# A change to a kernel

A Trainium2 kernel in Tile. Each change is traced through the code before it is run; then its result is given, and at the end why.

## The inputs

From the reference program:

~~~python
D_MODEL = 1024
BATCH = 1
SEQ = 256
DEPTH = 4
N_MEM = 256
HEAD_DIM = 64
N_MIX_HEADS = 12
MIX_WIDTH = N_MIX_HEADS * HEAD_DIM
N_MEM_HEADS = 4
MEM_WIDTH = N_MEM_HEADS * HEAD_DIM
D_FF = 2816
CHUNK = 128
BLOCK_Q = 128
ROPE_THETA = 10000.0
DILATED_GROUPS = ((128, 1), (512, 4), (2048, 16))
HEADS_PER_DIL_GROUP = N_MIX_HEADS // len(DILATED_GROUPS)
DIL_OUT_WIDTH = HEADS_PER_DIL_GROUP * HEAD_DIM
RMS_EPS = 1e-6
LN_EPS = 1e-5
NEG_INF = -1e30
ATTN_SCALE = HEAD_DIM ** -0.5
MAX_POS_OFFSET = 1024
N_NORMS = 6
N_A = (DEPTH + 2) // 3
N_B = (DEPTH + 1) // 3
N_C = DEPTH // 3
A_IN = 2 * MIX_WIDTH + MEM_WIDTH
A_OUT = MIX_WIDTH + MEM_WIDTH
B_IN = 3 * MIX_WIDTH + MEM_WIDTH
B_OUT = DIL_OUT_WIDTH + MEM_WIDTH
C_IN = 3 * MIX_WIDTH + N_MIX_HEADS + MEM_WIDTH
C_OUT = MIX_WIDTH + MEM_WIDTH
kernel_name = 'hybrid_interleaved_gmlp_dilated_fox_macaron'
_drawn_inputs = setup_inputs
def setup_inputs(seed: int = 0) -> dict:
    key = jax.random.key(seed)
    ks = jax.random.split(key, 20)
    f32 = jnp.float32
    def dense(k, shape, fan_in):
        return jax.random.normal(k, shape, f32) * fan_in ** -0.5
    def gain(k, shape):
        return 1.0 + 0.02 * jax.random.normal(k, shape, f32)
    x = jax.random.normal(ks[0], (BATCH, SEQ, D_MODEL), f32)
    mem = jax.random.normal(ks[1], (BATCH, N_MEM, D_MODEL), f32)
    offset = jax.random.randint(ks[2], (BATCH, 1), 0, MAX_POS_OFFSET, dtype=jnp.int32)
    positions = (offset + jnp.arange(SEQ, dtype=jnp.int32)[None, :]).astype(jnp.int32)
    return {
        'x': x,
        'mem': mem,
        'positions': positions,
        'norm_g': gain(ks[3], (DEPTH, N_NORMS, D_MODEL)),
        'mem_norm_g': gain(ks[4], (DEPTH, D_MODEL)),
        'w_mem_kv': dense(ks[5], (DEPTH, D_MODEL, 2 * MEM_WIDTH), D_MODEL),
        'ffn_w_gate_up': dense(ks[6], (DEPTH, 2, D_MODEL, 2 * D_FF), D_MODEL),
        'ffn_w_down': dense(ks[7], (DEPTH, 2, D_FF, D_MODEL), D_FF),
        'a_w_in': dense(ks[8], (N_A, D_MODEL, A_IN), D_MODEL),
        'a_spatial_w': dense(ks[9], (N_A, N_MIX_HEADS, CHUNK, CHUNK), CHUNK),
        'a_spatial_b': gain(ks[10], (N_A, N_MIX_HEADS, CHUNK)),
        'a_v_norm_g': gain(ks[11], (N_A, MIX_WIDTH)),
        'a_w_out': dense(ks[12], (N_A, A_OUT, D_MODEL), A_OUT),
        'b_w_in': dense(ks[13], (N_B, D_MODEL, B_IN), D_MODEL),
        'b_w_out': dense(ks[14], (N_B, B_OUT, D_MODEL), B_OUT),
        'c_w_in': dense(ks[15], (N_C, D_MODEL, C_IN), D_MODEL),
        'c_forget_bias': jax.random.uniform(ks[16], (N_C, N_MIX_HEADS), f32, 1.0, 5.0),
        'c_w_out': dense(ks[17], (N_C, C_OUT, D_MODEL), C_OUT),
    }
def setup_inputs(seed=0):
    import zlib
    import numpy as np
    out = dict(_drawn_inputs(seed))
    spreads = {}
    factors = {'mem_norm_g': 7.029, 'a_spatial_b': 3.575, 'a_v_norm_g': 5.807}
    for name, (base, spread) in spreads.items():
        noise = np.random.default_rng([zlib.crc32(name.encode()), seed]).standard_normal(out[name].shape)
        drawn = base * np.exp(spread * noise) if base else spread * noise
        out[name] = __import__('jax').numpy.asarray(drawn.astype(out[name].dtype))
    for name, factor in factors.items():
        out[name] = (out[name] * factor).astype(out[name].dtype)
    return out
~~~

## The kernel

This version passes the check below. Parts that the changes do not touch are left out, as marked.

~~~python
from collections import deque
from contextlib import ExitStack
import numpy as np
import concourse.bass as bass
import concourse.tile as tile
from concourse import mybir
from concourse._compat import with_exitstack
F32 = mybir.dt.float32
F32R = mybir.dt.float32r
I32 = mybir.dt.int32
BF16 = mybir.dt.bfloat16
AF = mybir.ActivationFunctionType
ALU = mybir.AluOpType
AX = mybir.AxisListType
P = 128
SEQ = 256
D = 1024
KD = D // P
DFF = 2816
NF = DFF // P
DEPTH = 4
NH = 12
HD = 64
MIX = NH * HD
MEMW = 256
EPS = 1e-6
LN_EPS = 1e-5
BIG = 1e30
RING = 10
RAW = 3
HELD = 8
GRP = 4
def pairs(*cols):
    return tuple((c, c + P) for c in cols)
MIX_GROUPS = {
# ... lines 36 to 40 left out
MIX_COLS = {
# ... lines 42 to 45 left out
N_OUT = {0: 8, 1: 4, 2: 8}
SETS = 6
SEVEN = (2, 4)
FILL = {1: (2, 2), 3: (1, 1)}
QUADS = 8
# ... lines 51 to 53 left out
    def fill(n):
        nonlocal nd, order
        order += [("D", l, f, nd + i) for i in range(n)]
        nd += n
# ... lines 58 to 67 left out
def quads(l, f, s):
    return [("Q", l, f, s, q, h) for q in (0, 2, 1, 3) for h in range(2)]
def group_units(width):
    per = min(1024 // width, 8) if width != 384 else 2
    k = 0
    while k < KD:
        n = min(per, KD - k)
        yield k, n
        k += n
def group_width(rng):
    return sum(b - a for a, b in rng)
def mem_units(l):
    return [("K", l, 0), ("K", l, 1), ("V", l, 0), ("V", l, 1)]
# ... lines 81 to 97 left out
def load_order():
    order = []
    for key in plan():
        if key[0] != "S":
            order.append(key)
        elif key[4:] == (0, 0):
            order += quads(*key[1:4])
    return order
def unit_shape(key):
    if key[0] in ("g", "u", "e", "S", "Q"):
        return 2, 512
    if key[0] == "V":
        return 4, 256
    if key[0] == "R":
        return key[4], group_width(MIX_GROUPS[key[1] % 3][key[2]])
    if key[0] in ("C", "K"):
        return 8, 128
    return 1, 1024
# ... lines 116 to 118 left out
    def rows(w, k, n):
        return w[k * P:(k + n) * P].reshape(n, P, -1).transpose(1, 0, 2)
# ... lines 121 to 168 left out
class Trunk:
    def __init__(self, ctx, tc, io):
        self.ctx, self.tc, self.nc, self.io = ctx, tc, tc.nc, io
        pool = lambda name, bufs=1, **kw: ctx.enter_context(tc.tile_pool(name=name, bufs=bufs, **kw))
        self.const = pool("const")
        self.wp = pool("wp")
        self.main = pool("main")
        self.small = pool("small", 4)
        self.ps = pool("ps", space=bass.MemoryType.PSUM)
# ... lines 178 to 189 left out
        self.bg = deque()
# ... lines 191 to 193 left out
    def rot(self, *shape):
        t = self.ps.tile([P, 512], F32, tag="rot", name="rot", bufs=4)
        return t
    def acc(self):
        return self.ps.tile([P, 1024], F32, tag="acc", name="acc", bufs=2)
    def fetch(self, out, key):
        a, b = unit_shape(key)
        o = self.offs[key]
        self.nc.sync.dma_start(out=out, in_=self.io["w"][o:o + P * a * b].rearrange("(p n) -> p n", p=P))
    def load_next(self):
        if self.loaded == len(self.raw_order):
            return
        key = self.raw_order[self.loaded]
        a, b = unit_shape(key)
        t = self.wp.tile([P, 1024], F32, tag="raw", name="raw", bufs=RAW)
        self.fetch(t[:, :a * b], key)
        self.raws.append((t, a * b))
        self.loaded += 1
    def new_quad(self, fp, l, f, s):
        self.quad = [None] * 4
        self.quad_pool = fp
        self.quad_set = (l, f, s)
        self.quad_loads = deque(quads(l, f, s))
    def load_quad(self):
        key = self.quad_loads.popleft()
        q, h = key[4:]
        if h == 0:
            pool, tag = ((self.main, "rows"), (self.main, "mgh"), (self.main, "mgl"), (self.quad_pool, "q22"))[q]
            self.quad[q] = pool.tile([P, 2, 1024], F32, tag=tag, name="quad")
        self.fetch(self.quad[q][:, h, :], key)
    def quads_for(self, key):
        if self.quad is None or self.quad_set != key[1:4]:
            return None
        return max(0, len(self.quad_loads) - (QUADS - (2 * min(key[4], 3) + key[5] + 1)))
    def can_split(self):
        key = self.plan[self.split_n]
        return key[0] != "S" or self.quads_for(key) == 0
    def operand(self, op, h):
        b11, b12, b21, b22 = (t if t is None else t[:, h, :] for t in self.quad)
        add = lambda x, y: self.nc.vector.tensor_tensor(out=x, in0=x, in1=y, op=ALU.add)
        if op == 2:
            add(b11, b12)
        elif op == 3:
            add(b11, b22)
        elif op == 4:
            add(b12, b22)
        elif op == 5:
            add(b21, b11)
        return (b11, b21, b11, b11, b12, b21, b22)[op]
    def split_next(self):
        key = self.plan[self.split_n]
        hi = self.wp.tile([P, 1024], F32R, tag="hi", name="hi", bufs=RING)
        lo = self.wp.tile([P, 1024], F32R, tag="lo", name="lo", bufs=RING)
# ... lines 247 to 256 left out
    def pump(self, lag=1, most=2):
        while most and self.split_n < len(self.plan) and self.split_n < self.released + RING - lag and self.can_split():
            self.split_next()
            most -= 1
    def split(self, hi, lo, src):
        self.nc.scalar.activation(out=hi, in_=src, func=AF.Copy)
        self.nc.vector.tensor_tensor(out=lo, in0=src, in1=hi.bitcast(F32), op=ALU.subtract)
    def take(self, *key):
        assert self.plan[self.taken] == key, (self.plan[self.taken], key)
        while not self.ready:
            self.split_next()
        a, b = unit_shape(key)
        self.taken += 1
        return tuple(t[:, :a * b].rearrange("p (a b) -> p a b", a=a) for t in self.ready.popleft())
    def slot(self, free=0):
        self.released += free
        if self.quad_loads:
            self.load_quad()
        if self.bg:
            self.bg.popleft()()
        self.pump()
    def flush(self, n=0):
        while len(self.bg) > n:
            self.bg.popleft()()
    def mm3(self, out, a, b, start, stop):
        mm = self.nc.tensor.matmul
        mm(out, a[0], b[0], start=start, stop=False)
        mm(out, a[0], b[1], start=False, stop=False)
        mm(out, a[1], b[0], start=False, stop=stop)
    def rows_chunk(self, out, x, k, t, w, kk, start, stop):
        lh = tuple(v[:, k, t * P:(t + 1) * P] for v in x)
        self.mm3(out, lh, tuple(v[:, kk, :] for v in w), start, stop)
    def cols_unit(self, out, x, w):
        for k in range(KD):
            self.mm3(out, tuple(v[:, k, :] for v in w), tuple(v[:, k, :] for v in x), k == 0, k == KD - 1)
    def rsqrt(self, out, ss, eps_tile):
        g = self.nc.gpsimd
        g.tensor_tensor(out=out, in0=ss, in1=eps_tile, op=ALU.add)
        g.tensor_tensor(out=out, in0=out, in1=self.neghalf, op=ALU.pow)
    def gain(self, l, n, tag):
        t = self.main.tile([P, D], F32, tag=tag, name=tag)
        self.nc.sync.dma_start(out=t, in_=self.io["norm_g"][l, n].partition_broadcast(P))
        return t
    def ln_stages(self, st, t, ps, post_scale, post_eps, gpost, gpre):
# ... lines 301 to 303 left out
        junk = lambda: self.main.tile([P, D], BF16, tag="junk", name="junk")
        ss = self.small.tile([P, 1], F32, tag="ss", name="ss", bufs=8)
        r = self.small.tile([P, 1], F32, tag="r", name="r", bufs=8)
        ss2 = self.small.tile([P, 1], F32, tag="ss2", name="ss2", bufs=8)
        r2 = self.small.tile([P, 1], F32, tag="r2", name="r2")
        x = self.x[t]
        def rows():
            if st["rows"] is None:
                st["rows"] = self.main.tile([P, 2, D], F32, tag="rows", name="rows")
            return st["rows"][:, t, :]
        def s1():
            nc.scalar.activation(out=junk(), in_=ps, func=AF.Square, scale=post_scale, accum_out=ss)
            nc.vector.tensor_tensor(out=rows(), in0=ps, in1=gpost, op=ALU.mult)
            self.rsqrt(r, ss, post_eps)
        def s2():
            nc.vector.scalar_tensor_tensor(out=x, in0=rows(), scalar=r, in1=x, op0=ALU.mult, op1=ALU.add)
        def s3():
            nc.scalar.activation(out=junk(), in_=x, func=AF.Square, scale=1 / 32, accum_out=ss2)
            self.rsqrt(r2, ss2, self.eps1)
        def s4():
            nc.vector.scalar_tensor_tensor(out=rows(), in0=x, scalar=r2, in1=gpre, op0=ALU.mult, op1=ALU.mult)
        out = []
        if ps is not None:
# ... lines 327 to 330 left out
    def transpose_rows(self, rows, xt, t, n=KD, keep=None):
        nc = self.nc
        for k0 in range(0, n, 4):
            ps = self.rot()
            for k in range(k0, k0 + 4):
                nc.tensor.transpose(ps[:, (k - k0) * P:(k - k0 + 1) * P], rows[:, k * P:(k + 1) * P], self.ident)
            src = ps.rearrange("p (k t) -> p k t", k=4)
            self.split(xt[0][:, k0:k0 + 4, t * P:(t + 1) * P], xt[1][:, k0:k0 + 4, t * P:(t + 1) * P], src)
            if keep is not None:
                nc.scalar.activation(out=keep(t, k0 // 4), in_=ps, func=AF.Copy)
    def new_xt(self, a="xth", b="xtl"):
        return tuple(self.main.tile([P, KD, SEQ], F32R, tag=n, name=n) for n in (a, b))
    def boundary(self, ys, post, pre):
        st = {}
        gpost = None if post is None else post[0]
        scale, eps = (None, None) if post is None else post[1:]
        def turn(t):
            for stage in self.ln_stages(st, t, None if ys is None else ys[t], scale, eps, gpost, pre):
                stage()
        def trans(t, keep=None):
            if t == 0:
                self.xt = self.new_xt()
            self.transpose_rows(st["rows"][:, t, :], self.xt, t, keep=keep)
        self.trans = trans
        return turn
    def keep(self, t, half):
        self.xf[t, half] = self.main.tile([P, 512], F32, tag="snap", name="xf", bufs=4)
        return self.xf[t, half]
    def setup(self):
        nc, io, c = self.nc, self.io, self.const
        self.x = [c.tile([P, D], F32, name=f"x{t}") for t in range(2)]
        self.ident = c.tile([P, P], F32, name="ident")
        nc.sync.dma_start(out=self.x[0], in_=io["x"][:P, :])
        self.gpre = self.gain(0, 0, "gpre")
# ... lines 365 to 369 left out
        thin = c.tile([P, 96], F32, name="thin")
        self.neghalf, self.eps1, self.eps16 = (thin[:, i:i + 1] for i in range(3))
        self.r_mem = thin[:, 4:6]
        self.mg = thin[:, 8:8 + DEPTH * KD]
        nc.gpsimd.memset(self.neghalf, -0.5)
        nc.gpsimd.memset(self.eps1, EPS)
        nc.gpsimd.memset(self.eps16, 16 * EPS)
        turn = self.boundary(None, None, self.gpre)
        turn(0)
        self.trans(0, keep=self.keep)
        turn(1)
        self.pump(most=RING)
    def setup2(self, fp):
        nc, io, c = self.nc, self.io, self.const
        self.tri1 = c.tile([P, SEQ], F32, name="tri1")
        self.R = c.tile([P, SEQ], F32, name="R")
        def loads():
            nc.sync.dma_start(out=self.tri1, in_=io["tri1"])
            nc.sync.dma_start(out=self.mg, in_=io["mem_g"])
        def squares(t):
            m = self.main.tile([P, D], F32, tag="gpost", name="memrow")
            nc.sync.dma_start(out=m, in_=io["mem"][t * P:(t + 1) * P, :])
            ss = self.small.tile([P, 1], F32, tag="ss", name="ss", bufs=8)
            nc.scalar.activation(out=self.main.tile([P, D], BF16, tag="junk", name="junk"), in_=m, func=AF.Square,
                                 scale=1 / 32, accum_out=ss)
            self.rsqrt(self.r_mem[:, t:t + 1], ss, self.eps1)
        def inverse():
            ps = self.rot()
            for t in range(2):
                d = self.main.tile([P, SEQ], F32, tag="memraw", name="memf", bufs=2)
                nc.vector.tensor_scalar(out=d[:, :P], in0=self.ident, scalar1=self.r_mem[:, t:t + 1], scalar2=None,
                                        op0=ALU.mult)
                nc.tensor.matmul(ps[:, t * P:(t + 1) * P], self.tri1[:, P:2 * P], d[:, :P], start=True, stop=True)
            nc.vector.tensor_copy(out=self.R, in_=ps[:, :SEQ])
        return [loads, lambda: squares(0), lambda: squares(1), inverse]
    def rope_tables(self, fp):
        nc, io, c = self.nc, self.io, self.const
        self.cos = c.tile([P, 2, HD], F32, name="cos")
        self.sin = c.tile([P, 2, HD], F32, name="sin")
        H = HD // 2
        pi = self.small.tile([P, 2], I32, tag="mn", name="pi")
        rt = fp.tile([P, 256], F32, name="rt")
        pf = rt[:, 224:226]
        inv = rt[:, 192:192 + H]
        a, b, kt = (rt[:, 2 * H * i:2 * H * i + 2 * H].rearrange("p (t h) -> p t h", t=2) for i in range(3))
        parts = []
        rest = 2 * np.pi
        for bits in (8, 11, 11):
            e = np.floor(np.log2(rest)) + 1 - bits
            p = float(np.floor(rest * 2.0 ** -e) * 2.0 ** e)
            parts.append(p)
            rest -= p
        parts.append(float(np.float32(rest)))
        magic = 12582912.0
        lim = 3.1415925
        def angles():
            nc.sync.dma_start(out=pi, in_=io["pos"])
            nc.sync.dma_start(out=inv, in_=io["inv_freq"][0].partition_broadcast(P))
            nc.vector.tensor_copy(out=pf, in_=pi)
            for t in range(2):
                nc.vector.tensor_scalar(out=a[:, t], in0=inv, scalar1=pf[:, t:t + 1], scalar2=None, op0=ALU.mult)
        def reduce(dst, src, unit, shift):
            nc.vector.tensor_scalar(out=kt, in0=src, scalar1=float(np.float32(1 / (2 * np.pi * unit))),
                                    scalar2=shift, op0=ALU.mult, op1=ALU.add)
            nc.vector.tensor_scalar(out=kt, in0=kt, scalar1=magic, scalar2=None, op0=ALU.add)
            nc.vector.tensor_scalar(out=kt, in0=kt, scalar1=magic, scalar2=None, op0=ALU.subtract)
            for p in parts:
                nc.vector.scalar_tensor_tensor(out=dst, in0=kt, scalar=-p * unit, in1=src, op0=ALU.mult, op1=ALU.add)
                src = dst
        def table(tab, shift):
            if shift:
                nc.vector.tensor_scalar(out=b, in0=b, scalar1=float(np.float32(np.pi / 2)), scalar2=None, op0=ALU.add)
            nc.vector.tensor_scalar(out=b, in0=b, scalar1=lim, scalar2=-lim, op0=ALU.min, op1=ALU.max)
            nc.scalar.activation(out=tab[:, :, H:], in_=b, func=AF.Sin)
            nc.vector.tensor_scalar(out=tab[:, :, :H], in0=tab[:, :, H:], scalar1=1.0 if shift else -1.0, scalar2=None,
                                    op0=ALU.mult)
        return [angles, lambda: reduce(a, a, 4096.0, 0.0), lambda: reduce(b, a, 1.0, 0.25),
                lambda: table(self.cos, 0.25), lambda: reduce(b, a, 1.0, 0.0), lambda: table(self.sin, 0.0)]
    def ffn(self, l, f, post_next, pre_next, last=False):
        nc, tc = self.nc, self.tc
        with tc.tile_pool(name=f"ffn{l}{f}", bufs=1, reuse_waits="tile") as fp:
# ... lines 451 to 453 left out
            def silu(T, g):
                nc.scalar.activation(out=T, in_=g, func=AF.Tanh, scale=0.5)
                nc.vector.scalar_tensor_tensor(out=T, in0=T, scalar=1.0, in1=g, op0=ALU.add, op1=ALU.mult)
            def tile_T():
                return fp.tile([P, 512], F32, tag="T", name="T", bufs=4)
            def pair(w, ps, i, t):
                for kk in range(2):
                    k = 2 * i + kk
                    self.rows_chunk(ps, xt, k, t, w, kk, k == 0, k == 7)
            def turn_set(s, t):
                if t == 0:
                    if s == SETS - 1:
                        hs[s] = tuple(fp.tile([P, 2, SEQ], F32R, tag=n, name=n) for n in ("eh", "el"))
                    else:
                        hs[s] = tuple(fp.tile([P, 4, SEQ], F32R, tag=n, name=n, bufs=2) for n in ("hh", "hl"))
                n = 2 if s == SETS - 1 else 4
                ps = self.rot()
                for k in range(n):
                    nc.tensor.transpose(ps[:, k * P:(k + 1) * P], T[s][t][:, k * P:(k + 1) * P], self.ident)
                self.split(*(h[:, :n, t * P:(t + 1) * P] for h in hs[s]),
                           ps[:, :n * P].rearrange("p (k t) -> p k t", k=n))
            T = {}
            def first_set():
                T[0] = [tile_T(), tile_T()]
                held = [self.take("g", l, f, 0, i) for i in range(4)]
                for t in range(2):
                    g = self.rot()
                    for i in range(4):
                        pair(held[i], g, i, t)
                        self.slot(t)
                    silu(T[0][t], g)
                    u = self.rot()
                    if t == 0:
                        held.extend(self.take("u", l, f, 0, i) for i in range(4))
                    for i in range(4):
                        pair(held[4 + i], u, i, t)
                        self.slot(t)
                        if t == 0 and i == 2:
                            self.trans(1, keep=self.keep)
                    nc.vector.tensor_tensor(out=T[0][t], in0=T[0][t], in1=u, op=ALU.mult)
            def half(c, s, after=None):
                ps = [self.rot() for _ in range(2)]
                for i in range(4):
                    w = self.take(c, l, f, s, i)
                    for t in range(2):
                        pair(w, ps[t], i, t)
                    self.slot(1)
                    if i == 1 and after:
                        after()
                return ps
            def sums():
                x11, x12, x21, x22 = (self.xf[t, h] for t in range(2) for h in range(2))
                tt = nc.vector.tensor_tensor
                out = []
                for dst, a, b, op in ((x22, x21, x22, ALU.subtract), (x21, x11, x21, ALU.subtract),
                                      (x11, x22, x11, ALU.subtract), (x12, x12, x11, ALU.add)):
                    tt(out=dst, in0=a, in1=b, op=op)
                    y = tuple(fp.tile([P, 4, P], F32R, tag=n, name=n, bufs=4) for n in ("sh", "sl"))
                    self.split(*(v.rearrange("p a b -> p (a b)") for v in y), dst)
                    out.append(y)
                S1, S3, S2, S4 = out
                a11 = tuple(v[:, 0:4, 0:P] for v in xt)
                a12 = tuple(v[:, 4:8, 0:P] for v in xt)
                a22 = tuple(v[:, 4:8, P:] for v in xt)
                return a11, a12, S1, S2, S3, a22, S4
            def product(s, op, ps, fresh=False, after=None):
                for h in range(2):
                    w = self.take("S", l, f, s, op, h)
                    for kk in range(2):
                        a = tuple(v[:, 2 * h + kk, :] for v in left[op])
                        for i, j in ((0, 0), (0, 1), (1, 0)):
                            nc.tensor.matmul(ps, a[i], w[j][:, kk, :], start=fresh and h == kk == i == j == 0,
                                             stop=h == kk == i == 1, skip_group_check=True)
                    if h and after:
                        after()
                    self.slot(1)
            def snap(ps):
                t = self.main.tile([P, 512], F32, tag="snap", name="snap", bufs=4)
                nc.scalar.activation(out=t, in_=ps, func=AF.Copy)
                return t
            def seven(s):
                tt = nc.vector.tensor_tensor
                v = {}
                a, b, c = self.rot(), self.rot(), self.rot()
                T0, T1 = T[s]
                keep = lambda n: lambda: v.__setitem__(n, snap(a))
                product(s, 0, a, True, keep("P1"))
                def c11():
                    tt(out=v["P1"], in0=v["P1"], in1=b, op=ALU.add)
                    silu(T0, v["P1"])
                product(s, 1, b, True, c11)
                turned(s - 1)
                product(s, 2, c, True)
                product(s, 3, a, False, keep("U2"))
                fill(2)
                def c22():
                    v["U3"] = snap(a)
                    tt(out=v["U3"], in0=c, in1=v["U3"], op=ALU.subtract)
                product(s, 4, a, False, c22)
                fill(2)
                def c21():
                    silu(T1, a)
                    tt(out=T1, in0=T1, in1=v["U3"], op=ALU.mult)
                product(s, 5, a, False, c21)
                def c12():
                    tt(out=v["U2"], in0=c, in1=v["U2"], op=ALU.subtract)
                    tt(out=T0, in0=T0, in1=v["U2"], op=ALU.mult)
                product(s, 6, c, False, c12)
            first_set()
            left = sums()
            if (l, f) == (0, 0):
                self.bg.extend(self.setup2(fp) + self.rope_tables(fp))
            gn = {"pre": None}
            def gains():
                gn["post"] = self.gain(l, post_next[0], "gpost")
                if pre_next:
                    gn["pre"] = self.gain(*pre_next, "gpre")
            self.bg.append(gains)
            ys = [self.acc() for _ in range(2)]
            def hT(j, t):
                return tuple(h[:, j % 4, t * P:(t + 1) * P] for h in hs[j // 4])
            def down(j, t, w):
                a = hT(j, t)
                mm = nc.tensor.matmul
                for x, y in ((a[0], w[0]), (a[0], w[1]), (a[1], w[0])):
                    for n in range(2):
                        mm(ys[t][:, n * 512:(n + 1) * 512], x, y[:, 0, n * 512:(n + 1) * 512],
                           start=(j == 0 and x is a[0] and y is w[0]),
                           stop=(j == NF - 1 and x is a[1]))
            def fill(n):
                nonlocal nd
                for _ in range(n):
                    w = self.take("D", l, f, nd)
                    for t in range(2):
                        down(nd, t, w)
                    nd += 1
                    self.slot(1)
            def turned(s):
                turn_set(s, 0)
                turn_set(s, 1)
            for s in range(1, SETS):
                T[s] = [tile_T(), tile_T()]
                if s + 1 in SEVEN:
                    self.new_quad(fp, l, f, s + 1)
                if s in SEVEN:
                    seven(s)
                    if s == max(SEVEN) and f == 0:
                        self.bg.extend(self.mem_gained(l))
                    continue
                after = lambda s=s: turned(s - 1)
                if s == SETS - 1:
                    ps = half("e", s, after)
                    for t in range(2):
                        silu(T[s][t][:, :SEQ], ps[t][:, :SEQ])
                        nc.vector.tensor_tensor(out=T[s][t][:, :SEQ], in0=T[s][t][:, :SEQ], in1=ps[t][:, SEQ:], op=ALU.mult)
                    continue
                ps = half("g", s, after)
                for t in range(2):
                    silu(T[s][t], ps[t])
                fill(FILL[s][0])
                ps = half("u", s)
                for t in range(2):
                    nc.vector.tensor_tensor(out=T[s][t], in0=T[s][t], in1=ps[t], op=ALU.mult)
                fill(FILL[s][1])
            held = [self.take("D", l, f, j) for j in range(nd, NF)]
# ... lines 619 to 634 left out
    def mem_chunk(self, k):
        m = self.main.tile([P, SEQ], F32, tag="memraw", name="memraw", bufs=2)
        self.nc.sync.dma_start(out=m, in_=self.io["mem_t"][k * P:(k + 1) * P, :])
        return m
    def mem_gained(self, l):
        nc = self.nc
        self.memg = self.new_xt("mgh", "mgl")
        def prep(k):
            m = self.mem_chunk(k)
            g = self.mg[:, l * KD + k:l * KD + k + 1]
            hi, lo = (v[:, k, :] for v in self.memg)
            nc.scalar.activation(out=hi, in_=m, func=AF.Copy, scale=g)
            nc.vector.scalar_tensor_tensor(out=lo, in0=m, scalar=g, in1=hi.bitcast(F32), op0=ALU.mult, op1=ALU.subtract)
        return [lambda k=k: prep(k) for k in range(KD)]
    def mem_kv(self, l):
        nc = self.nc
        km = self.mp.tile([P, 2, SEQ], F32, name="km")
        vm = self.mp.tile([P, 2, SEQ], F32, name="vm")
        ps = self.rot().rearrange("p (a b) -> p a b", a=2)
        for c in range(2):
            self.cols_unit(ps[:, c, :], self.memg, self.take("K", l, c))
            self.slot(1)
        nc.vector.tensor_tensor(out=km, in0=ps, in1=self.R.unsqueeze(1).to_broadcast([P, 2, SEQ]), op=ALU.mult)
        self.trans(1)
        ps = self.rot().rearrange("p (a b) -> p a b", a=2)
# ... lines 660 to 665 left out
        for t in range(2):
            nc.scalar.activation(out=vm[:, t, :], in_=ps[:, t, :], func=AF.Copy, scale=self.r_mem[:, t:t + 1])
        return km, vm
    def take_rows(self, l, g):
        n = group_width(MIX_GROUPS[l % 3][g])
        return n, [(k, m, self.take("R", l, g, k, m)) for k, m in group_units(n)]
    def rows_pass(self, held, t, xt):
        n, units = held
        ps = self.rot()
        for k, m, w in units:
            for kk in range(m):
                self.rows_chunk(ps[:, :n], xt, k + kk, t, w, kk, k + kk == 0, k + kk == KD - 1)
            self.slot(t)
        return ps
    def in_rows(self, l, g, xt):
        n = group_width(MIX_GROUPS[l % 3][g])
        ps = [self.rot() for _ in range(2)]
        for k, m in group_units(n):
            w = self.take("R", l, g, k, m)
            for t in range(2):
                for kk in range(m):
                    self.rows_chunk(ps[t][:, :n], xt, k + kk, t, w, kk, k + kk == 0, k + kk == KD - 1)
            self.slot(1)
        return ps
    def cols_halves(self, l, c, xt, done):
        s = {}
        def half(i):
            if i == 0:
                s["ps"] = self.rot().rearrange("p (a b) -> p a b", a=2)
            self.cols_unit(s["ps"][:, i, :], xt, self.take("C", l, c + i))
            self.slot(1)
            if i == 1:
                done(s["ps"])
        return [lambda: half(0), lambda: half(1)]
    def in_cols(self, l, c, xt):
        got = []
        for f in self.cols_halves(l, c, xt, got.append):
            f()
        return got[0]
    def q_mem(self, l, c0, xt):
        qm = self.mp.tile([P, 2, SEQ], F32, name="qm")
        ps = self.in_cols(l, c0, xt)
        self.nc.scalar.activation(out=qm, in_=ps, func=AF.Copy, scale=-0.125)
        return qm
    def weigh(self, p, mn, den):
        nc = self.nc
        nc.scalar.activation(out=p, in_=p, func=AF.Exp, scale=-1.0, bias=mn, accum_out=den)
        rd = self.small.tile([P, 1], F32, tag="rd", name="rd")
        nc.vector.reciprocal(out=rd, in_=den)
        nc.vector.tensor_scalar(out=p, in0=p, scalar1=rd, scalar2=None, op0=ALU.mult)
    def turn_probs(self, blocks, dsts):
        nc = self.nc
        for b0 in range(0, len(blocks), 4):
            n = min(4, len(blocks) - b0)
            ps = self.rot()
            for i in range(n):
                nc.tensor.transpose(ps[:, i * P:(i + 1) * P], blocks[b0 + i], self.ident)
            src = ps[:, :n * P].rearrange("p (a b) -> p a b", b=P)
            if b0:
                nc.scalar.activation(out=dsts[:, b0:b0 + n, :], in_=src, func=AF.Copy)
            else:
                nc.vector.tensor_copy(out=dsts[:, b0:b0 + n, :], in_=src)
    def pair_steps(self, mp, blk, q, k, v, i, vcol, yt, soft, o, tiles, last):
        nc = self.nc
        def step(t):
# ... lines 731 to 733 left out
            def S():
                sp = self.acc().rearrange("p (e k) -> p e k", e=2)
                for e in range(2):
                    nc.tensor.matmul(sp[:, e, :w], q[e * HD:(e + 1) * HD, i, t * P:(t + 1) * P],
                                     k[e * HD:(e + 1) * HD, i, :w], start=True, stop=True)
                p = s["p"] = mp.tile([P, 2, SEQ], F32, tag="p", name="p", bufs=self.pbufs)
                soft(p, sp, i, t, w)
            def T():
                pt = s["pt"] = mp.tile([P, 4, P], F32, tag="pt", name="pt", bufs=2)
                self.turn_probs([s["p"][:, e, b * P:(b + 1) * P] for e in range(2) for b in range(nk)], pt)
            def V():
                dst = o(i, t)
                for b in range(nk):
                    for e in range(2):
                        c = vcol + (2 * i + e) * HD
                        nc.tensor.matmul(dst[e * HD:(e + 1) * HD], v[:, b, c:c + HD], s["pt"][:, e * nk + b, :],
                                         start=(b == 0), stop=(b == nk - 1))
                last(i, t)
            return S, T, V
        return [step(t) for t in range(2)]
    def mem_steps(self, mp, qm, km, vm, yt, blk):
        nc = self.nc
        ops = {}
        def soft(p, sp, i, t, w):
            mn = self.small.tile([P, 2], F32, tag="mn", name="mn")
            nc.vector.tensor_reduce(out=mn, in_=sp[:, :, :SEQ], axis=AX.X, op=ALU.min)
            den = self.small.tile([P, 2], F32, tag="md", name="md")
            rd = self.small.tile([P, 2], F32, tag="mrd", name="mrd")
            for e in range(2):
                nc.scalar.activation(out=p[:, e, :], in_=sp[:, e, :SEQ], func=AF.Exp, scale=-1.0, bias=mn[:, e:e + 1],
                                     accum_out=den[:, e:e + 1])
            nc.vector.reciprocal(out=rd, in_=den)
            for e in range(2):
                nc.vector.tensor_scalar(out=p[:, e, :], in0=p[:, e, :], scalar1=rd[:, e:e + 1], scalar2=None, op0=ALU.mult)
        def o(i, t):
            if i == 0:
                ops[t] = self.rot()[:, :2 * P].rearrange("p (a b) -> p a b", a=2)
            return ops[t][:, i, :]
        def last(i, t):
            if i == 1:
                self.split(yt[0][:, blk:blk + 2, t * P:(t + 1) * P], yt[1][:, blk:blk + 2, t * P:(t + 1) * P], ops[t])
        a, b = (self.pair_steps(mp, blk, qm, km, vm, i, 0, yt, soft, o, lambda t: 2, last) for i in range(2))
        return [a[0], b[0]], [a[1], b[1]]
    def weave(self, seq):
        for x in seq:
            if isinstance(x, tuple):
                step, part = x
                step["sto".index(part)]()
                if part == "o":
                    self.pump()
            else:
                x()
    def out_first(self, l, n, yt, post, pre):
        o = {"w": [], "y": [], "n": n, "yt": yt}
        def chain():
            o["turn"] = self.boundary(o["y"], (post, 1 / 32, self.eps1), pre)
            o["turn"](0)
        return o, [lambda j=j: self.out_step(l, o, 0, j) for j in range(n)], chain
    def out_step(self, l, o, t, j):
        if j == 0:
            o["y"].append(self.acc())
        if t == 0:
            o["w"].append(self.take("O", l, j))
        w = o["w"][j]
        a = tuple(v[:, j, t * P:(t + 1) * P] for v in o["yt"])
        for x, y in ((a[0], w[0]), (a[0], w[1]), (a[1], w[0])):
            for h in range(2):
                self.nc.tensor.matmul(o["y"][t][:, h * 512:(h + 1) * 512], x, y[:, 0, h * 512:(h + 1) * 512],
                                      start=(j == 0 and x is a[0] and y is w[0]),
                                      stop=(j == o["n"] - 1 and x is a[1]))
        self.slot(t)
    def out_rest(self, l, o):
        self.trans(0, keep=self.keep)
        for j in range(o["n"]):
            self.out_step(l, o, 1, j)
        o["turn"](1)
    def mixer(self, l, j):
        kind = "abc"[l % 3]
        self.pbufs = (3, 4, 3)[l % 3]
        with self.tc.tile_pool(name=f"mix{l}", bufs=1, reuse_waits="tile") as mp:
            self.mp = mp
            getattr(self, "mix_" + kind)(mp, l, j, self.xt)
    def gains(self, l):
        return self.gain(l, 3, "gpost"), self.gain(l, 4, "gpre")
    def mix_a(self, mp, l, j, xt):
        nc, io = self.nc, self.io
        sw = mp.tile([P, NH, P], F32, name="sw")
        nc.sync.dma_start(out=sw, in_=io["sw"][j])
        bt = mp.tile([P, 6, P], F32, name="bt")
        for e in range(2):
            nc.sync.dma_start(out=bt[e * HD:(e + 1) * HD], in_=io["sb"][j, e].partition_broadcast(HD))
        vg = mp.tile([P, MIX], F32, name="vg")
        nc.sync.dma_start(out=vg, in_=io["vg"][j].partition_broadcast(P))
        vr = mp.tile([P, 2, MIX], F32, name="vr")
        ut = mp.tile([P, 6, SEQ], F32, name="ut")
        def gelu(ps, n, dst):
            z = mp.tile([P, 512], F32, tag="z2", name="z2", bufs=2)[:, :n]
            nc.scalar.activation(out=z, in_=ps, func=AF.Square)
            nc.gpsimd.tensor_scalar(out=z, in0=z, scalar1=0.044715, scalar2=1.0, op0=ALU.mult, op1=ALU.add)
            nc.vector.tensor_tensor(out=z, in0=z, in1=ps, op=ALU.mult)
            nc.scalar.activation(out=z, in_=z, func=AF.Tanh, scale=float(np.sqrt(2 / np.pi)))
            nc.vector.scalar_tensor_tensor(out=dst, in0=z, scalar=1.0, in1=ps, op0=ALU.add, op1=ALU.mult)
        def norm(t):
            bs = self.small.tile([P, 3, 6], F32, tag="bs", name="bs", bufs=2)
            for i in range(3):
                nc.vector.bn_stats(out=bs[:, i, :], in_=vr[:, t, i * 256:(i + 1) * 256])
            mv = self.small.tile([P, 2], F32, tag="mv", name="mv", bufs=2)
            nc.vector.bn_aggr(out=mv, in_=bs)
            r = self.small.tile([P, 1], F32, tag="vr", name="vr_", bufs=4)
            nc.vector.tensor_scalar(out=r, in0=mv[:, 1:2], scalar1=4.0, scalar2=16 * LN_EPS, op0=ALU.mult, op1=ALU.add)
            nc.gpsimd.tensor_tensor(out=r, in0=r, in1=self.neghalf, op=ALU.pow)
            nc.vector.scalar_tensor_tensor(out=vr[:, t, :], in0=vr[:, t, :], scalar=mv[:, 0:1], in1=vg,
                                           op0=ALU.subtract, op1=ALU.mult)
            nc.gpsimd.tensor_scalar(out=vr[:, t, :], in0=vr[:, t, :], scalar1=r, scalar2=None, op0=ALU.mult)
        held = [self.take_rows(l, 0)]
        first = [self.rows_pass(held[0], 0, xt)]
        held.append(self.take_rows(l, 1))
        first.append(self.rows_pass(held[1], 0, xt))
        km, vm = self.mem_kv(l)
        gpost, gpre = self.gains(l)
        gelu(first[0], 512, vr[:, 0, 0:512])
        gelu(first[1][:, :256], 256, vr[:, 0, 512:768])
        a = self.rows_pass(held[0], 1, xt)
        b = self.rows_pass(held[1], 1, xt)
        gelu(a, 512, vr[:, 1, 0:512])
        gelu(b[:, :256], 256, vr[:, 1, 512:768])
        qm = self.q_mem(l, 0, xt)
        nc.gpsimd.tensor_tensor(out=sw, in0=sw, in1=self.tri1[:, :P].unsqueeze(1).to_broadcast([P, NH, P]), op=ALU.mult)
        nc.vector.tensor_scalar(out=bt, in0=bt, scalar1=0.5, scalar2=None, op0=ALU.mult)
        for t in range(2):
            norm(t)
        yt = self.new_xt("mgh", "mgl")
        def gate(i, ps):
            gelu(ps.rearrange("p a b -> p (a b)"), 512, ut[:, 2 * i:2 * i + 2, :].rearrange("p a b -> p (a b)"))
        def mixing(i):
            m = self.rot().rearrange("p (h c d) -> p h c d", h=2, c=2)
            for pr in range(2):
                for c in range(2):
                    for e in range(2):
                        h = 4 * i + 2 * pr + e
                        nc.tensor.matmul(m[e * HD:(e + 1) * HD, pr, c, :], vr[:, c, h * HD:(h + 1) * HD], sw[:, h, :],
                                         start=True, stop=True)
            g = mp.tile([P, 2, 2, P], F32, tag="z2", name="g", bufs=2)
            nc.vector.tensor_tensor(out=g, in0=m, in1=bt[:, 2 * i:2 * i + 2, :].unsqueeze(2).to_broadcast([P, 2, 2, P]),
                                    op=ALU.add)
            gf = g.rearrange("p h c d -> p (h c d)")
            nc.vector.tensor_tensor(out=gf, in0=gf, in1=ut[:, 2 * i:2 * i + 2, :].rearrange("p a b -> p (a b)"), op=ALU.mult)
            self.split(*(v[:, 2 * i:2 * i + 2, :].rearrange("p a b -> p (a b)") for v in yt), gf)
        m0, m1 = self.mem_steps(mp, qm, km, vm, yt, 6)
# ... lines 883 to 891 left out
    def mix_b(self, mp, l, j, xt):
        nc = self.nc
        mask = mp.tile([P, 3, SEQ], F32, name="mb")
        nc.sync.dma_start(out=mask, in_=self.io["mask_b"])
        qk = mp.tile([P, 12, SEQ], F32, name="qk")
        vr = mp.tile([P, 2, 2, 384], F32, name="vr")
        H = HD // 2
        def rope(ps, t):
            a = mp.tile([P, 512], F32, tag="p", name="ra", bufs=4)
            b = mp.tile([P, 512], F32, tag="p", name="rb", bufs=4)
            p3, a3, b3 = (v.rearrange("p (h d) -> p h d", d=HD) for v in (ps, a, b))
            nc.vector.tensor_tensor(out=a3, in0=p3, in1=self.cos[:, t, :].unsqueeze(1).to_broadcast([P, 8, HD]), op=ALU.mult)
            for lo, hi in ((0, H), (H, HD)):
                nc.vector.tensor_tensor(out=b3[:, :, lo:hi], in0=p3[:, :, H - lo:HD - lo],
                                        in1=self.sin[:, t, lo:hi].unsqueeze(1).to_broadcast([P, 8, H]), op=ALU.mult)
            nc.vector.tensor_tensor(out=a, in0=a, in1=b, op=ALU.add)
            return a
        def turn(c0, nq, a, t):
            ps = self.rot().rearrange("p (k c) -> p k c", k=4)
            for k in range(4):
                nc.tensor.transpose(ps[:, k, :], a[:, k * P:(k + 1) * P], self.ident)
            for c, d, f in ((0, nq, -0.125), (nq, 4, 1.0)):
                if d > c:
                    nc.scalar.activation(out=qk[:, c0 + c:c0 + d, t * P:(t + 1) * P], in_=ps[:, c:d, :], func=AF.Copy,
                                         scale=f)
        def turn1(a, t):
            ps = self.rot().rearrange("p (k c) -> p k c", k=4)
            for k in range(4):
                nc.tensor.transpose(ps[:, k, :], a[:, k * P:(k + 1) * P], self.ident)
            for c, d, f in ((0, 2, 1.0), (2, 4, -0.125)):
                nc.scalar.activation(out=qk[:, 4 + c:4 + d, t * P:(t + 1) * P], in_=ps[:, c:d, :], func=AF.Copy, scale=f)
        h0 = self.take_rows(l, 0)
        r0 = rope(self.rows_pass(h0, 0, xt), 0)
        h1 = self.take_rows(l, 1)
        r1 = rope(self.rows_pass(h1, 0, xt), 0)
        km, vm = self.mem_kv(l)
        gpost, gpre = self.gains(l)
        turn(0, 3, r0, 0)
        turn1(r1, 0)
        r0 = rope(self.rows_pass(h0, 1, xt), 1)
        r1 = rope(self.rows_pass(h1, 1, xt), 1)
        ps = self.in_rows(l, 2, xt)
# ... lines 934 to 939 left out
        def step(sp, t):
# ... lines 941 to 944 left out
            def qi(g):
                return (0, 1, 2, 6, 7, 8)[3 * sp + g]
            def ki(g):
                return (3, 4, 5, 9, 10, 11)[3 * sp + g]
            def S():
                s["p"] = []
                for e in range(2):
# ... lines 952 to 955 left out
                    p = mp.tile([P, 3, SEQ], F32, tag="p", name="bp", bufs=4)[:, :, :w]
                    mn = self.small.tile([P, 1], F32, tag="bmn", name="bmn")
                    den = self.small.tile([P, 1], F32, tag="bden", name="bden")
# ... lines 959 to 962 left out
            def T():
                s["pt"] = []
                for e in range(2):
                    pt = mp.tile([P, 6, P], F32, tag="pt", name="bpt", bufs=2)
                    self.turn_probs([s["p"][e][:, g, b * P:(b + 1) * P] for g in range(3) for b in range(nk)], pt)
                    s["pt"].append(pt)
            def V():
                o = self.rot()[:, :P]
                for b in range(3 * nk):
                    for e in range(2):
                        c = (2 * (b // nk) + e) * HD
                        nc.tensor.matmul(o[e * HD:(e + 1) * HD], vr[:, sp, b % nk, c:c + HD], s["pt"][e][:, b, :],
                                         start=(b == 0), stop=(b == 3 * nk - 1))
                self.split(*(v[:, sp, t * P:(t + 1) * P] for v in yt), o)
# ... lines 977 to 981 left out
            def unit(i):
                if i == 0:
                    ps.extend(self.rot() for _ in range(2))
                k, m = units[i]
                w = self.take("R", l, g, k, m)
                for t in range(2):
                    for kk in range(m):
                        self.rows_chunk(ps[t][:, :n], xt, k + kk, t, w, kk, k + kk == 0, k + kk == KD - 1)
                self.slot(1)
                if i == len(units) - 1:
                    done(ps)
            return [lambda i=i: unit(i) for i in range(len(units))]
        r = []
        def v_rest(ps):
            for t in range(2):
                nc.scalar.activation(out=vr[:, 1, t, :], in_=ps[t][:, :384], func=AF.Copy)
        def turn_last():
            for t in range(2):
                turn(8, 1, r[t], t)
# ... lines 1001 to 1013 left out
    def mix_c(self, mp, l, j, xt):
        nc = self.nc
        mask = mp.tile([P, SEQ], F32, name="mc")
        nc.sync.dma_start(out=mask, in_=self.io["mask_c"])
        fb = mp.tile([P, NH], F32, name="fb")
        nc.sync.dma_start(out=fb, in_=self.io["fbias"][j].partition_broadcast(P))
        qT = mp.tile([P, 6, SEQ], F32, name="qT")
        kT = mp.tile([P, 6, SEQ], F32, name="kT")
        vr = mp.tile([P, 2, MIX], F32, name="vr")
        lf = mp.tile([P, 2, NH], F32, name="lf")
        ta = mp.tile([P, 2, NH], F32, name="ta")
        ct = mp.tile([NH, SEQ], F32, name="ct")
        cr = mp.tile([P, 2, NH], F32, name="cr")
        cb = mp.tile([P, NH, SEQ], F32, name="cb")
        def evac(ps, t):
            nc.scalar.activation(out=vr[:, t, 0:512], in_=ps[0], func=AF.Copy)
            nc.vector.tensor_tensor(out=lf[:, t, :], in0=ps[1][:, 256:268], in1=fb, op=ALU.add)
            nc.scalar.activation(out=vr[:, t, 512:768], in_=ps[1][:, 0:256], func=AF.Copy)
# ... lines 1032 to 1036 left out
        gpost, gpre = self.gains(l)
# ... lines 1038 to 1043 left out
        def sums():
            tri, ones = self.tri1[:, :P], self.tri1[:, P:]
            a = self.rot()
            nc.tensor.matmul(a[:NH, :SEQ], lf[:, 0, :], self.tri1, start=True, stop=False)
            nc.tensor.matmul(a[:NH, P:SEQ], lf[:, 1, :], tri, start=False, stop=True)
            nc.scalar.activation(out=ct, in_=a[:NH, :SEQ], func=AF.Copy)
            b = self.rot()
            nc.tensor.matmul(b[:, 0:NH], tri, lf[:, 0, :], start=True, stop=True)
            nc.tensor.matmul(b[:, NH:2 * NH], ones, lf[:, 0, :], start=True, stop=False)
            nc.tensor.matmul(b[:, NH:2 * NH], tri, lf[:, 1, :], start=False, stop=True)
            nc.vector.tensor_copy(out=cr, in_=b[:, :2 * NH].rearrange("p (t h) -> p t h", t=2))
            d = self.dram.tile([NH, SEQ], F32, name="cd")
            nc.gpsimd.dma_start(out=d, in_=ct)
            nc.gpsimd.dma_start(out=cb, in_=d.rearrange("h s -> (h s)").partition_broadcast(P).rearrange("p (h s) -> p h s", h=NH))
        def qk(i, ps):
            nc.scalar.activation(out=qT[:, i, :], in_=ps[:, 0, :], func=AF.Copy, scale=-0.125)
            nc.scalar.activation(out=kT[:, i, :], in_=ps[:, 1, :], func=AF.Copy)
# ... lines 1061 to 1063 left out
        def soft(p, sp, i, t, w):
            for e in range(2):
                h = 2 * i + e
                pe = p[:, e, :w]
                mn = self.small.tile([P, 1], F32, tag="bmn", name="cmn")
                den = self.small.tile([P, 1], F32, tag="bden", name="cden")
                nc.vector.scalar_tensor_tensor(out=pe, in0=sp[:, e, :w], scalar=cr[:, t, h:h + 1], in1=cb[:, h, :w],
                                               op0=ALU.subtract, op1=ALU.add)
                nc.vector.tensor_tensor_reduce(out=pe, in0=pe, in1=mask[:, SEQ - w:], scale=1.0, scalar=3e38,
                                               op0=ALU.add, op1=ALU.min, accum_out=mn)
                self.weigh(pe, mn, den)
        def out(i, t):
            if t == 0:
                ops[i] = self.rot()[:, :SEQ]
            return ops[i][:, t * P:(t + 1) * P]
        def last(i, t):
            if i >= 3:
                self.split(*(v[:, i, t * P:(t + 1) * P] for v in yt), ops[i][:, t * P:(t + 1) * P])
            elif t == 1:
                self.split(yt[0][:, i, :], yt[1][:, i, :], ops[i])
# ... lines 1084 to 1100 left out
    def run(self):
        nj = {0: 0, 1: 0, 2: 0}
        self.setup()
        for l in range(DEPTH):
            self.ffn(l, 0, (1,), (l, 2))
            self.mixer(l, nj[l % 3])
            nj[l % 3] += 1
            last = l == DEPTH - 1
            self.ffn(l, 1, (5,), None if last else (l + 1, 0), last)
@with_exitstack
def trunk_kernel(ctx: ExitStack, tc: tile.TileContext, io):
    Trunk(ctx, tc, io).run()
def kernel(**inputs):
# ... lines 1114 to 1132 left out
    for name, a in host.items():
        a = np.ascontiguousarray(a)
        arrays[f"in_{name}"] = a
        io[name] = nc.dram_tensor(f"in_{name}", a.shape, mybir.dt.from_np(a.dtype), kind="ExternalInput").ap()
    io["out"] = nc.dram_tensor("out_x", (SEQ, D), F32, kind="ExternalOutput").ap()
# ... lines 1138 to 1142 left out
~~~

## The check

Each version is built for the chip and then run in the instruction-level simulator with its race detector on. The run must end, and the outputs must be finite and agree with the reference within bounds. A version can fail by a data race, a semaphore race, a deadlock, NaN or inf, wrong values, a read of memory that it has not written, or a refusal by the build. The simulator fills memory that was never written with NaN and refuses most reads of bytes that still belong to an earlier tile. Tile gives a tile its slot at its first write; tiles of one tag take their slots in the order in which the code first writes them, while other ready work may be reordered; a deadlock over slots is found when the kernel is built.

## Change 1, to the kernel above

~~~diff
--- before.py
+++ after.py
@@ -379,7 +379,7 @@
         self.trans(0, keep=self.keep)
         turn(1)
         self.pump(most=RING)
-    def setup2(self, fp):
+    def setup2(self):
         nc, io, c = self.nc, self.io, self.const
         self.tri1 = c.tile([P, SEQ], F32, name="tri1")
         self.R = c.tile([P, SEQ], F32, name="R")
@@ -491,14 +491,14 @@
                         if t == 0 and i == 2:
                             self.trans(1, keep=self.keep)
                     nc.vector.tensor_tensor(out=T[0][t], in0=T[0][t], in1=u, op=ALU.mult)
-            def half(c, s, after=None):
+            def half(c, s, after=None, at=1):
                 ps = [self.rot() for _ in range(2)]
                 for i in range(4):
                     w = self.take(c, l, f, s, i)
                     for t in range(2):
                         pair(w, ps[t], i, t)
                     self.slot(1)
-                    if i == 1 and after:
+                    if i == at and after:
                         after()
                 return ps
             def sums():
@@ -561,8 +561,6 @@
                 product(s, 6, c, False, c12)
             first_set()
             left = sums()
-            if (l, f) == (0, 0):
-                self.bg.extend(self.setup2(fp) + self.rope_tables(fp))
             gn = {"pre": None}
             def gains():
                 gn["post"] = self.gain(l, post_next[0], "gpost")
@@ -597,12 +595,16 @@
                     self.new_quad(fp, l, f, s + 1)
                 if s in SEVEN:
                     seven(s)
+                    if s == min(SEVEN) and (l, f) == (0, 0):
+                        self.bg.extend(self.setup2())
+                    if s == min(SEVEN) and (l, f) == (0, 1):
+                        self.bg.extend(self.rope_tables(fp))
                     if s == max(SEVEN) and f == 0:
                         self.bg.extend(self.mem_gained(l))
                     continue
                 after = lambda s=s: turned(s - 1)
                 if s == SETS - 1:
-                    ps = half("e", s, after)
+                    ps = half("e", s, after, 2)
                     for t in range(2):
                         silu(T[s][t][:, :SEQ], ps[t][:, :SEQ])
                         nc.vector.tensor_tensor(out=T[s][t][:, :SEQ], in0=T[s][t][:, :SEQ], in1=ps[t][:, SEQ:], op=ALU.mult)
@@ -828,9 +830,8 @@
         ut = mp.tile([P, 6, SEQ], F32, name="ut")
         def gelu(ps, n, dst):
             z = mp.tile([P, 512], F32, tag="z2", name="z2", bufs=2)[:, :n]
-            nc.scalar.activation(out=z, in_=ps, func=AF.Square)
-            nc.gpsimd.tensor_scalar(out=z, in0=z, scalar1=0.044715, scalar2=1.0, op0=ALU.mult, op1=ALU.add)
-            nc.vector.tensor_tensor(out=z, in0=z, in1=ps, op=ALU.mult)
+            nc.scalar.activation(out=z, in_=ps, func=AF.Square, scale=float(np.sqrt(0.044715)))
+            nc.vector.scalar_tensor_tensor(out=z, in0=z, scalar=1.0, in1=ps, op0=ALU.add, op1=ALU.mult)
             nc.scalar.activation(out=z, in_=z, func=AF.Tanh, scale=float(np.sqrt(2 / np.pi)))
             nc.vector.scalar_tensor_tensor(out=dst, in0=z, scalar=1.0, in1=ps, op0=ALU.add, op1=ALU.mult)
         def norm(t):
@@ -844,7 +845,7 @@
             nc.gpsimd.tensor_tensor(out=r, in0=r, in1=self.neghalf, op=ALU.pow)
             nc.vector.scalar_tensor_tensor(out=vr[:, t, :], in0=vr[:, t, :], scalar=mv[:, 0:1], in1=vg,
                                            op0=ALU.subtract, op1=ALU.mult)
-            nc.gpsimd.tensor_scalar(out=vr[:, t, :], in0=vr[:, t, :], scalar1=r, scalar2=None, op0=ALU.mult)
+            nc.scalar.activation(out=vr[:, t, :], in_=vr[:, t, :], func=AF.Copy, scale=r)
         held = [self.take_rows(l, 0)]
         first = [self.rows_pass(held[0], 0, xt)]
         held.append(self.take_rows(l, 1))
~~~

### Trace

1. The diff in order.
 - `setup2(self, fp)` becomes `setup2(self)`. Its body is unchanged: const tiles `tri1` and `R`, main tag "gpost" (`memrow`), small "ss", main "junk", "memraw" and one "rot" tile.
 - `half` gains `at=1`; `if i == at and after` decides where `turned(s-1)` runs.
 - The `self.bg.extend(self.setup2(fp) + self.rope_tables(fp))` before `gains` is removed.
 - After `seven(2)` in ffn (0,0), `setup2()` enters `bg`. After `seven(2)` in ffn (0,1), `rope_tables(fp)` enters `bg`.
 - The set-5 call becomes `half("e", s, after, 2)`.
 - `gelu` in mix_a drops the gpsimd op, scales the Square, and uses one vector `scalar_tensor_tensor` on tag "z2".
 - `norm` scales `vr` by `r` on the Scalar engine instead of gpsimd.

2. gelu arithmetic. Old: z = x², then 0.044715·z+1, then ·x. New: `func=AF.Square, scale=float(np.sqrt(0.044715))` gives 0.044715·x², then `scalar=1.0, in1=ps, op0=ALU.add, op1=ALU.mult` gives (z+1)·x. The two are equal. The vector op reads z from SBUF and `ps` from PSUM, one PSUM tensor input, which is allowed, and writes SBUF.

3. norm. `nc.scalar.activation(out=vr[:, t, :], in_=vr[:, t, :], func=AF.Copy, scale=r)` takes a [P,1] scale. The Trainium skill's ScalarE page says scale may be a per-partition pointer operand. `r` is written by the gpsimd pow before it, and `vr` by the vector op; both are cross-engine edges on tiles that Tile tracks. The output is the same product as before.

4. `at=2` in set 5. Does `turned(4)` still precede its readers? `hs[4]` is read by `down(j)` for j 16..19, and `fill` is not called inside `half`. NF is 22 and the remaining "D" units come after the loop in `held`. The rot tiles: `half` holds two, and `turned` takes two more in turn, within `bufs=4`. T tiles: T[4] holds two and T[5] two, within 4. Closes.

5. rope_tables in ffn (0,1). `cos` and `sin` are first read outside `rope_tables` in mix_b, layer 1, which follows ffn (0,1) and (1,0). The six callbacks enter `bg` after set 2; set 3 alone gives 4+1+4+1 = 10 slots. `rt` lives in that ffn's own `fp`, 1 KiB per partition, as it did in (0,0). The "mn" tile `pi` takes one of 4 slots. Nothing in these callbacks uses "rot" or "gpost". Closes.

6. setup2 readers. `self.mg` is read by `mem_gained(0)`, whose callbacks enter `bg` after `seven(4)`; the queue is first in, first out, so `loads` precedes them in program order. `R`, `tri1` and `r_mem` are first read outside `setup2` in mixer 0. Each new position is written before its reader in code.

7. Slots of setup2's temporaries. Old order in `bg` for (0,0): loads, squares(0), squares(1), inverse, six rope callbacks, then `gains`. `memrow` used the "gpost" slot twice, both were read by their Square, and only then did `self.gain(l, post_next[0], "gpost")` write the gain tile.
 New order: `self.bg.append(gains)` is alone in the queue. Set 1 runs `half("g", 1, after)`, and its first `self.slot(1)` pops `gains`. The gain tile `gn["post"]` is written there by its DMA and takes the "gpost" slot. `self.main = pool("main")` has bufs=1 and `gain` passes no bufs, so there is exactly one slot.

8. After `seven(2)`, `setup2()` is queued. Set 3, `half("g", 3, after)`: i=0 slot pops `loads`; i=1 pops `squares(0)`; i=2 pops `squares(1)`; i=3 pops `inverse`. `squares(0)` does `m = self.main.tile([P, D], F32, tag="gpost", name="memrow")` and then a DMA into it. That first write needs the slot that `gn["post"]` holds.

9. Question: could `gn["post"]` already be released? It is local to `ffn`; the printed part only assigns it. Its use is in left-out lines (619 to 634, after `held = [self.take("D", l, f, j) for j in range(nd, NF)]`). The printed `s1` shows what a post gain is for: `nc.vector.tensor_tensor(out=rows(), in0=ps, in1=gpost, op=ALU.mult)` with `ps` the accumulator `ys[t]`. `ys` completes with `stop=(j == NF - 1 ...)`, j = 21, after all sets 3, 4 and 5. The release of the gain tile waits for all accessors, so it lies after set 5. The data cannot be overwritten silently; the memrow DMA is held instead.

10. Question: can the held memrow work simply be delayed until after the boundary, since other ready work may be reordered? The chain behind it: memrow DMA → Square with `accum_out=ss` → `rsqrt` → `self.r_mem` → in `inverse`, `d` → `nc.tensor.matmul(ps[:, t * P:(t + 1) * P], self.tri1[:, P:2 * P], d[:, :P], ...)`. That `ps` is `self.rot()`, whose first write is this matmul. Tiles of one tag are first written in code order. All later "rot" tiles come behind it: `ps = half("u", 3)` takes two, `seven(4)` three, `half("e", 5, ...)` two, and every `turned` more.

11. Walk the cycle. The u-half of set 3 cannot write its rot tile until `inverse` has written its own. `inverse` needs both `r_mem` columns, hence both memrow tiles. The first memrow needs the gain tile's release. That needs the boundary's multiply on finished `ys`. Finished `ys` needs `down` for j = 12..21, which needs T[3] to T[5], which need the rot tiles of set 3's u-half and later. The cycle is closed, and reordering cannot open it because every edge is a data edge, a same-tag first-write order or the wait for the single "gpost" slot.

12. A second link points the same way: `squares(0)` also takes a "junk" tile, one slot, before the boundary's own `junk()` tile in `s1`. The boundary's Square must then come after the squares' first write, which is held by the same gain tile. Even without "rot", a cycle through "junk" would remain if the boundary's multiply were the release point and were tied to that order; the "rot" cycle needs only the first of these two conditions.

13. Other layers: `setup2` runs only in (0,0), so no second instance. The mixer changes give no fault. The one assumption is that the left-out tail reads `gn["post"]`, which has no other purpose.

14. Weighing: the arithmetic changes and the moved turns hold. The moved `setup2` puts memrow behind the live gain tile in a single-slot tag, with the matmul on "rot" behind it, on every schedule. Forecast: the build stops with a deadlock over slots before any simulation.

Verdict before the run: it deadlocks (chance of passing: 5 in 100).

### Result

The version deadlocked.

~~~text
DeadlockException: Deadlock detected!
Tile memrow_939 (needed by I-940, InstDMACopy from kernel.py::391) is waiting for a slot of tag 'gpost' of pool 'main' (bufs=1); all of that tag's slots are held by gpost_400.
Tile gpre_1941 (needed by I-1942, InstDMACopy from kernel.py::298) is waiting for a slot of tag 'gpre' (without tag= or offset=, a tile's tag is its name) of pool 'main' (bufs=1); all of that tag's slots are held by gpre_402.
Tile raw_1130 (needed by I-1131, InstDMACopy from kernel.py::202) is waiting for a slot of tag 'raw' (without tag= or offset=, a tile's tag is its name) of pool 'wp' (bufs=3); all of that tag's slots are held by raw_882, raw_896, raw_924.
Tile hi_1090 (needed by I-1093, InstActivation from kernel.py::262) is waiting for a slot of tag 'hi' (without tag= or offset=, a tile's tag is its name) of pool 'wp' (bufs=10); all of that tag's slots are held by hi_1012, hi_1034, hi_1053, hi_1072, hi_851, hi_866, hi_878, hi_892, hi_946, hi_987.
If the tiles on a line above must be live at the same time, raise bufs= for their tag or give some of them another tag.
  line 1139, in kernel: with tile.TileContext(nc) as tc:
~~~

## Trying a fix

Step 11 closed this cycle. The message's memrow_939 is the first `memrow` tile of `squares`, and gpost_400 is the post gain that `gains` writes in set 1. A repair must queue `gains` behind `setup2` in ffn (0,0); every other ffn can keep its present order.

~~~diff
--- before.py
+++ after.py
@@ -567,5 +567,6 @@
                 if pre_next:
                     gn["pre"] = self.gain(*pre_next, "gpre")
-            self.bg.append(gains)
+            if (l, f) != (0, 0):
+                self.bg.append(gains)
             ys = [self.acc() for _ in range(2)]
             def hT(j, t):
@@ -597,5 +598,5 @@
                     seven(s)
                     if s == min(SEVEN) and (l, f) == (0, 0):
-                        self.bg.extend(self.setup2())
+                        self.bg.extend(self.setup2() + [gains])
                     if s == min(SEVEN) and (l, f) == (0, 1):
                         self.bg.extend(self.rope_tables(fp))
~~~

Both `memrow` tiles now take the "gpost" slot before the gain, and each is released by its Square, which needs nothing later. Set 3 offers ten slots for five callbacks, so `gains` runs before the boundary and before `mem_gained`. The extra rot tile of `inverse` joins two held by the half, within four. The remaining risk is the left-out tail and a fault that the deadlock hid, perhaps in the moved rope tables. Chance of passing: 88 in 100.

The patched version passed the check.

The run confirms that the deadlock is gone and that the later callbacks fit; it does not single out the rot edge, and the patched version was not run on a chip. The patch cures the fault for the check by restoring the order of `memrow` before the gain. It gives up only the early load of both gains in ffn (0,0). The paragraph before the patch says that a repair must queue `gains` behind `setup2`, which is too strict: the message also names more slots or another tag, and a tag of its own for `memrow`, where memory allows it, would remove the wait on the gain tile too. No hunk was tested alone, and no other printed place needs the same mend.

## Why change 1 failed

The rule comes from the stated check: a slot goes to a tile at its first write, and tiles of one tag are first written in code order. With one slot, a long-lived tile must not come before a temporary on which its last reader depends. Before the change, `setup2` and the rope callbacks stood ahead of `gains` in `bg`, so both `memrow` tiles were read and released first.

On a chip. The build stops while the instructions are being ordered, so no program exists and nothing reaches a chip.

The trace in hindsight. The forecast was right. Steps 7 and 8 decided it: `gains` pops at the first slot of set 1, `squares(0)` at the second slot of set 3, with one "gpost" slot. Steps 9 to 11 close the cycle. The message confirms the holder and the waiter; the rot edge stays an inference, and so does the link through "junk" in step 12, which the trace states with a condition.

Step 9 rested on the left-out tail of `ffn` for the use of `gn["post"]`. The patched version keeps the gelu, norm, `at=2` and rope changes and passes, which agrees with steps 2 to 5 for this check, though none of those hunks was run alone.

To carry over. When background callbacks are moved later, list every tag that they share with the code they are moved past, and check that long-lived tiles do not now hold all of its slots before the first write of a temporary on which one of their own readers depends. With bufs=1, as here, one such tile is enough.
